# A change to a kernel

A Trainium2 kernel in Tile. Each change is traced through the code before it is run; then its result is given, and at the end why.

## The inputs

From the reference program:

~~~python
D_MODEL = 1024
BATCH = 1
SEQ = 128
DEPTH = 2
DEC_BATCH = 1
DEC_SEQ = 512
PAST_LEN = 128
GRID_W = 64
HEAD_DIM = 64
NA_HEADS = 4
NA_WIN_R = 8
NA_WIN_C = 16
MLA_HEADS = 4
MLA_NOPE = 64
MLA_ROPE = 32
MLA_V = 64
MLA_Q_RANK = 192
MLA_KV_RANK = 128
SWA_HEADS = 4
SWA_KV_HEADS = 2
SWA_WINDOW = 128
SWA_BLOCK = 128
POOL_WINDOWS = (2, 4, 8, 16)
POOL_GROUP = 64
N_POOL = len(POOL_WINDOWS)
POOL_WIDTH = N_POOL * POOL_GROUP
BRANCH_W = 256
N_BRANCH = 4
D_FF = 2752
CONV_W = 3
Q_BLOCK = 128
ROPE_BASE = 10000.0
EPS = 1e-6
NEG_INF = -1e30
ATT_SCALE = HEAD_DIM ** -0.5
MLA_SCALE = (MLA_NOPE + MLA_ROPE) ** -0.5
IN_A = 3 * NA_HEADS * HEAD_DIM
IN_B = MLA_Q_RANK + MLA_KV_RANK + MLA_ROPE
IN_C = (SWA_HEADS + 2 * SWA_KV_HEADS) * HEAD_DIM
IN_D = POOL_WIDTH
IN_DIM = IN_A + IN_B + IN_C + IN_D
kernel_name = 'hybrid_diffusion_prefix_trunk_step'
~~~

The reference program's inputs, by name, type and shape:

~~~text
x_prompt: float32 [1, 128, 1024]
x_sample: float32 [1, 512, 1024]
cache_na_k: float32 [1, 2, 128, 4, 64]
cache_na_v: float32 [1, 2, 128, 4, 64]
cache_mla_ckv: float32 [1, 2, 128, 128]
cache_mla_krope: float32 [1, 2, 128, 32]
cache_swa_k: float32 [1, 2, 128, 2, 64]
cache_swa_v: float32 [1, 2, 128, 2, 64]
c: float32 [1, 1024]
c_ctx: float32 [1024]
w_mod: float32 [2, 1024, 6144]
b_mod: float32 [2, 6144]
g_attn_pre: float32 [2, 1024]
g_attn_post: float32 [2, 1024]
g_ffn_pre: float32 [2, 1024]
g_ffn_post: float32 [2, 1024]
w_in: float32 [2, 1024, 1888]
w_gate: float32 [2, 1024, 4096]
b_gate: float32 [2, 4096]
na_rpb: float32 [2, 4, 15, 31]
mla_q_norm: float32 [2, 192]
mla_w_uq: float32 [2, 192, 384]
mla_kv_norm: float32 [2, 128]
mla_w_ukv: float32 [2, 128, 512]
swa_sink: float32 [2, 4]
pool_w: float32 [2, 4, 64, 64]
pool_scale: float32 [2, 256]
w_branch: float32 [2, 4, 256, 1024]
w_out: float32 [2, 1024, 1024]
ffn_w_up: float32 [2, 1024, 5504]
ffn_conv: float32 [2, 3, 5504]
ffn_w_down: float32 [2, 2752, 1024]
~~~

## The kernel

This version passes the check below. Parts that the changes do not touch are left out, as marked.

~~~python
import numpy as np
import concourse.bacc as bacc
import concourse.bass as bass
import concourse.tile as tile
from concourse import mybir
from concourse.bass_utils import run_bass_kernel_spmd
F32 = mybir.dt.float32
F32R = mybir.dt.float32r
AF = mybir.ActivationFunctionType
ALU = mybir.AluOpType
PSUM = bass.MemoryType.PSUM
DRAM = bass.MemoryType.DRAM
AX = mybir.AxisListType.X
D = 1024
# ... lines 15 to 17 left out
TOK = 640
# ... lines 19 to 21 left out
MLA_SCALE = 96.0 ** -0.5
# ... lines 23 to 33 left out
C_ID, C_J, C_COSC, C_SINC, C_COSB, C_SINB, C_WIN, C_TP, C_TN, C_COR, C_INV = np.cumsum(
    [0, 128, 128, 256, 256, 128, 128, 64, 128, 128, 32]).tolist()
C_N = C_INV + 2
def constants():
# ... lines 38 to 42 left out
    def rope(half, pos):
        inv = f(10000.0) ** (-np.arange(half, dtype=f) / f(half))
        ang = pos.astype(f)[:, None] * inv.astype(f)[None, :]
        return np.cos(ang).astype(f), np.sin(ang).astype(f)
    t = np.arange(512)
    for half, c0, s0 in ((16, C_COSC, C_SINC), (8, C_COSB, C_SINB)):
        cr, sr = rope(half, t // 64)
        cc, sc = rope(half, t % 64)
        cos = np.concatenate([cr, cr, cc, cc], 1)
        sin = np.concatenate([-sr, sr, -sc, sc], 1)
        w = 4 * half
        for tab, o in ((cos, c0), (sin, s0)):
# ... lines 55 to 58 left out
    out[:, C_WIN:C_WIN + 64] = np.where((w >= start) & (w < start + 16), 0.0, NEG)
    i, j = p[:, None], p[None, :]
    out[:, C_TP:C_TP + 128] = np.where(j >= i, 0.0, NEG)
    out[:, C_TN:C_TN + 128] = np.where(j <= i, 0.0, NEG)
    for tile_i in range(2):
        for g in range(2):
            win = (2, 4, 8, 16)[tile_i * 2 + g]
            rows = slice(64 * g, 64 * g + 64)
# ... lines 67 to 76 left out
class Kernel:
    def __init__(self, nc, tc, i, o, cst, depth=DEPTH):
        self.nc, self.tc, self.i, self.o, self.depth = nc, tc, i, o, depth
        self.cst_dram = cst
        self.uid = 0
    def pool(self, name, bufs=1, space=None, side=None):
# ... lines 83 to 87 left out
        return self.tc.tile_pool(name=name, bufs=bufs, reuse_waits="tile", **kw)
    def t(self, pool, shape, tag, dt=F32, bufs=None):
        self.uid += 1
        kw = {} if bufs is None else {'bufs': bufs}
        return pool.tile(list(shape), dt, tag=tag, name=f"{tag}_{self.uid}", **kw)
    def ps(self, tag):
        return self.t(self.psp, [128, 512], tag, bufs=PSB[tag])
    def unit(self, src, a, b):
        nc = self.nc
        n = a * b
# ... lines 98 to 104 stand in the diff
    def split(self, hi, lo, src, scale=None):
        nc = self.nc
        if scale is None:
            nc.scalar.copy(hi, src)
            nc.vector.tensor_tensor(out=lo, in0=src, in1=hi.bitcast(F32), op=ALU.subtract)
        else:
            nc.scalar.mul(hi, src, scale)
            nc.vector.scalar_tensor_tensor(out=lo, in0=src, scalar=scale, in1=hi.bitcast(F32),
                                           op0=ALU.mult, op1=ALU.subtract)
    def row(self, n):
        return self.t(self.st, [128, 128], "row", bufs=1)[:n]
    def transpose(self, out, in_, ident):
        self.nc.tensor.transpose(out, in_, ident)
    def run(self):
        nc, tc = self.nc, self.tc
        from contextlib import ExitStack
        with ExitStack() as es:
            es.enter_context(nc.allow_low_precision("operands split exactly into two float32r parts"))
            self.psp = es.enter_context(self.pool("psum", space=PSUM))
            self.cp = es.enter_context(self.pool("const"))
            self.st = es.enter_context(self.pool("stat"))
# ... lines 126 to 129 left out
            self.cst = self.t(self.cp, [128, C_N], "cst")
            nc.scalar.dma_start(out=self.cst, in_=self.cst_dram)
            self.ident = self.cst[:, C_ID:C_ID + 128]
            self.J = self.cst[:, C_J:C_J + 128]
# ... lines 134 to 136 left out
            self.xin.append(self.i['x_prompt'][0])
            self.hT = self.t(self.hp, [128, 2, KT, TOK], "hT", F32R)
            self.acc = self.t(self.hp, [128, KT * TOK], "acc")
# ... lines 140 to 144 left out
            with self.pool("start", bufs=8) as sp:
# ... lines 146 to 149 left out
                for t in range(NT):
                    if t:
                        nc.sync.dma_start(out=x[:, t, :], in_=self.xin[t])
                    junk = self.t(self.hp, [128, 2, 1280], "yx", bufs=2)[:, 0, :D]
# ... lines 154 to 159 left out
    def cond(self):
# ... lines 161 to 165 left out
        nc.scalar.activation(th, rows, AF.Tanh, scale=0.5)
        nc.vector.scalar_tensor_tensor(out=th, in0=th, scalar=1.0, in1=rows, op0=ALU.add, op1=ALU.mult)
        ps = self.ps("tr")
        self.transpose(ps[:, :16], th, self.ident[:16, :16])
        self.sc = self.t(self.cp, [128, KT, 2], "silu_c")
        nc.vector.tensor_scalar(self.sc, ps[:, :16].rearrange("p (s k) -> p k s", s=2), 0.5, None,
                                op0=ALU.mult)
    def params(self, l):
        nc, i = self.nc, self.i
        L = {'l': l}
# ... lines 176 to 185 left out
        ps = self.ps("tr")
# ... lines 187 to 196 left out
        sink = self.t(self.cp, [128, 4], f"sink{l}")
# ... lines 198 to 219 left out
            ps = self.ps("tr")
# ... lines 221 to 223 left out
    def mod_units(self, l, start=None):
        nc, i = self.nc, self.i
        L = self.lay[l]
        for b in range(3):
            ps = self.ps("py")
            for k in range(KT):
                w = self.t(self.wp if start is None or b else start, [128, 2048], "w")
                nc.sync.dma_start(out=w, in_=i['w_mod'][l, 128 * k:128 * k + 128, b * 2048:b * 2048 + 2048])
                for g in range(4):
                    nc.tensor.matmul(ps[32 * g:32 * g + 2, :], lhsT=self.sc[:, k, :],
                                     rhs=w[:, 512 * g:512 * g + 512], start=k == 0, stop=k == KT - 1,
                                     tile_position=(0, 32 * g))
# ... lines 236 to 238 left out
    def mod_rows(self, l, b, ps, start):
        nc = self.nc
        L = self.lay[l]
# ... lines 242 to 254 left out
        tr = self.ps("tr")
        for k in range(4):
            self.transpose(tr[:, 128 * k:128 * k + 128], rows[:, 128 * k:128 * k + 128], self.ident)
        tv = tr.rearrange("p (b g r) -> p g b r", b=4, g=4)
# ... lines 259 to 268 left out
    def mod_gate(self, l, half):
        nc, i = self.nc, self.i
        L = self.lay[l]
# ... lines 272 to 275 left out
        bias = i['b_mod'][l, (3 * half + 2) * D:(3 * half + 3) * D].rearrange("(k p) -> k p", p=128)
# ... lines 277 to 292 left out
        nc.scalar.activation(junk, xt, AF.Square, accum_out=ss)
        r = self.rstd(ss, D)
        nc.vector.tensor_scalar(y, xt, r, None, op0=ALU.mult)
    def modulate(self, t, y, f, L, half):
# ... lines 297 to 300 left out
        for q in range(2):
            ps = self.ps("tr")
            pv = ps.rearrange("p (k n) -> p k n", k=4)
# ... lines 304 to 327 left out
    def nat(self, ps, t, units, n, c0=0):
# ... lines 329 to 333 left out
        for hi, lo in units:
            for a in range(hi.shape[1]):
# ... lines 336 to 338 left out
                nc.tensor.matmul(ps, lhsT=hT[:, 1, kk, c], rhs=hi[:, a, c0:c0 + n], start=False, stop=last)
# ... lines 340 to 348 left out
    def sweep(self, weights_outer, parts, offs):
        nc = self.nc
        n = len(parts)
        def step(ps, q, o):
            lh, ll, hi, lo = parts[q]
            c = slice(o, o + 128)
# ... lines 355 to 357 left out
        if weights_outer:
            pss = [self.ps("mm" if t < 3 else "sc") for t in range(NT)]
# ... lines 360 to 365 left out
                ps = self.ps("mm")
# ... lines 367 to 369 left out
    def win(self, l, c0, n, a):
        src = self.i['w_in'][l, :, c0:c0 + n].rearrange("(k p) n -> p k n", p=128)
        return [self.unit(src[:, a * u:a * u + a, :], a, n) for u in range(KT // a)]
    def attention_phase(self, l, mod, units):
        nc, i, tc = self.nc, self.i, self.tc
        L = self.lay[l]
# ... lines 376 to 378 left out
        with self.pool("att_r", side="right") as ap:
            self.ap, self.lp = ap, lp
            C = self.proj_c(l, units)
            yD = self.mixer_d(l)
            A = self.proj_a(l)
# ... lines 384 to 388 left out
            with tc.issue_after(self.anchor):
                self.taps(l)
                if l + 1 < self.depth:
                    self.lay.append(self.params(l + 1))
            left.__exit__(None, None, None)
            self.gates(l, 0, yA, mod, (0, 0, 0, 0, 0, 1, 2, 2))
            left = self.pool("out_l", side="left")
            lp = left.__enter__()
            self.mT = self.t(lp, [128, 2, KT, TOK], "mT", F32R)
            self.gates(l, 1, yB, mod, (2, 2, 2, 2, 1, 1, 1, 0), last=True)
            if l == 0:
                for half in range(2):
                    self.mod_gate(l, half)
        with self.pool("out_r", side="right") as rp:
# ... lines 403 to 418 stand in the diff
            cos = cos.unsqueeze(1).to_broadcast([128, 2, 2, w])
        else:
            o3, t3, x3 = [v.rearrange("p (h d) -> p h d", d=w) for v in (out, tmp, x)]
            cos = cos.to_broadcast([128, heads, w])
        nc.vector.tensor_tensor(out=o3, in0=x3, in1=cos, op=ALU.mult)
        sin = self.cst[:, sin0 + t * w:sin0 + t * w + w].rearrange("p (a b d) -> p a b d", a=2, b=2)
        t4 = tmp.rearrange("p (h a b d) -> p h a b d", a=2, b=2, d=half)
        x4 = x.rearrange("p (h a b d) -> p h a b d", a=2, b=2, d=half)
        for b in range(2):
            nc.vector.tensor_tensor(out=t4[:, :, :, b, :], in0=x4[:, :, :, 1 - b, :],
                                    in1=sin[:, :, b, :].unsqueeze(1).to_broadcast([128, heads, 2, half]), op=ALU.mult)
        nc.vector.tensor_tensor(out=o3, in0=o3, in1=t3, op=ALU.add)
    def units_c(self, l):
        return self.win(l, NC0, 256, 4), self.win(l, NC0 + 256, 256, 4)
    def proj_c(self, l, units):
        nc, i, lp = self.nc, self.i, self.lp
        q_u, kv_u = units
        B = self.t(lp, [128, 3328], "cb")
# ... lines 437 to 443 stand in the diff
            pq, pk = self.ps("mm"), self.ps("mm")
            self.nat(pq[:, :256], t, q_u, 256)
# ... lines 446 to 453 stand in the diff
            nc.scalar.copy(v[:, 1 + t, :], pk[:, 128:256])
            tr = self.ps("tr")
            tv = tr.rearrange("p (k n) -> p k n", k=4)
            for k in range(3):
                self.transpose(tv[:, k, :], s[:, 128 * k:128 * k + 128], self.ident)
            nc.vector.tensor_scalar(qT[:, :, 128 * t:128 * t + 128], tv[:, 0:2, :], 0.125, None, op0=ALU.mult)
            o = 128 + 128 * t if t < 4 else 768
            nc.scalar.copy(kT[:, o:o + 128], tv[:, 2, :])
            if t == 4:
                nc.scalar.dma_start(out=self.o[6][0, l].rearrange("t h d -> t (h d)"), in_=s[:, 256:384])
                nc.scalar.dma_start(out=self.o[7][0, l].rearrange("t h d -> t (h d)"), in_=v[:, 5, :])
        tr = self.ps("tr")
        self.transpose(tr[:, :128], ck[:, :128], self.ident)
        self.anchor = nc.scalar.copy(kT[:, 0:128], tr[:, :128]).ins
        nc.vector.tensor_copy(kT[:, 640:768], tr[:, :128])
        return qT, kT, v
    def proj_a(self, l):
        nc, i, lp = self.nc, self.i, self.lp
        S = self.t(lp, [128, 17 * 256], "slab", bufs=2)
        qT = S[:, 0:1280].rearrange("p (a n) -> p a n", a=2)
        kT = S[:, 1280:2816].rearrange("p (a n) -> p a n", a=2)
# ... lines 475 to 477 left out
        ck = self.stage()
        nc.scalar.dma_start(out=ck[:, :256], in_=i['cache_na_k'][0, l].rearrange("t h d -> t (h d)"))
        nc.scalar.dma_start(out=v[:, 5, :], in_=i['cache_na_v'][0, l].rearrange("t h d -> t (h d)"))
        for t in range(NT):
            pv = self.ps("mm")
            self.nat(pv[:, :256], t, v_u, 256)
            nc.scalar.copy(v[:, t, :], pv[:, :256])
        nc.scalar.dma_start(out=self.o[3][0, l].rearrange("t h d -> t (h d)"), in_=v[:, 4, :])
        for t in range(NT):
            pq = self.ps("mm")
            self.nat(pq[:, :256], t, q_u, 256)
            s = self.stage()
            nc.scalar.copy(s[:, :256], pq[:, :256])
            tr = self.ps("tr")
            tv = tr.rearrange("p (k n) -> p k n", k=4)
            for k in range(2):
                self.transpose(tv[:, k, :], s[:, 128 * k:128 * k + 128], self.J if t < 4 else self.ident)
            nc.vector.tensor_scalar(qT[:, :, 128 * t:128 * t + 128], tv[:, 0:2, :], 0.125, None, op0=ALU.mult)
        for m in range(2):
            u = self.win(l, 256 + 128 * m, 128, 8)[0]
            for o, n in CH:
                pk = self.ps("mm")
                self.tposed(pk[:, :n], u, (o, n))
                nc.scalar.copy(kT[:, m, o:o + n], pk[:, :n])
        tr = self.ps("tr")
        for m in range(2):
            self.transpose(tr[:, 128 * m:128 * m + 128], ck[:, 128 * m:128 * m + 128], self.ident)
            self.transpose(tr[:, 256 + 128 * m:384 + 128 * m], kT[:, m, 512:640], self.ident)
        nc.scalar.copy(kT[:, :, 640:768], tr[:, :256].rearrange("p (a n) -> p a n", a=2))
        s = self.stage()
        nc.vector.tensor_copy(s[:, :256], tr[:, 256:512])
        nc.scalar.dma_start(out=self.o[2][0, l].rearrange("t h d -> t (h d)"), in_=s[:, :256])
        return qT, kT, v
    def mixer_d(self, l):
        nc, i, lp = self.nc, self.i, self.lp
        L = self.lay[l]
        S = self.t(lp, [128, 17 * 256], "slab", bufs=2)
# ... lines 515 to 524 left out
        for m in range(2):
# ... lines 526 to 529 left out
            pk = self.ps("mm")
            self.tposed(pk[:, :384], u, CH[0])
            nc.scalar.copy(x[:, 8:392], pk[:, :384])
            pk = self.ps("mm")
            self.tposed(pk[:, :256], u, CH[1])
            nc.scalar.copy(x[:, 392:520], pk[:, :128])
            nc.scalar.copy(x[:, 528:656], pk[:, 128:256])
            def add(out, a, j0, j1, dm, dpl, p0=0):
                nc.vector.tensor_tensor(out=out[p0:, j0:j1], in0=a[p0:, j0 - dm:j1 - dm],
                                        in1=a[p0:, j0 + dpl:j1 + dpl], op=ALU.add)
            if m == 0:
                add(sa, x, 1, 664, 1, 0)
                add(sb, sa, 2, 663, 1, 1, 64)
                nc.scalar.copy(sb[0:64, 8:656], sa[0:64, 8:656])
                s = sb
            else:
                add(sa, x, 1, 664, 1, 0)
                add(sb, sa, 2, 663, 1, 1)
                add(sa, sb, 4, 661, 2, 2)
                add(sb, sa, 8, 657, 4, 4, 64)
                nc.scalar.copy(sb[0:64, 8:656], sa[0:64, 8:656])
                s = sb
            for o, st, k in ((8, 520, 0), (512, 136, 8)):
                for e in range(2):
                    v = s[:, o + st * e:o + st * e + 8]
                    nc.vector.tensor_tensor(out=v, in0=v, in1=self.cst[:, C_COR + 16 * m + k:C_COR + 16 * m + k + 8],
                                            op=ALU.mult)
            nc.vector.scalar_tensor_tensor(out=dl[m], in0=s[:, 8:656], scalar=self.cst[:, C_INV + m:C_INV + m + 1],
                                           in1=x[:, 8:656], op0=ALU.mult, op1=ALU.subtract)
            sc = L['pscale'][:, m:m + 1]
            for o, n, d0 in ((0, 512, 0), (512, 128, 520)):
                pk = self.ps("sc")
                nc.tensor.matmul(pk[:, :n], lhsT=pw[:, m, :], rhs=dl[m][:, d0:d0 + n], start=True, stop=True)
                nc.scalar.activation(y[:, 0, m, o:o + n], pk[:, :n], AF.Copy, scale=sc)
# ... lines 564 to 602 stand in the diff
        nm, den = self.stat(nh, "nm"), self.stat(nh, "den")
        for g in groups:
            sc = self.ps("sc").rearrange("p (h n) -> p h n", h=4)
            for j, h in enumerate(g):
                sv[h] = sc[:, j, :]
                nc.tensor.matmul(sv[h], lhsT=q_of(h), rhs=k_of(h), start=True, stop=True)
            nc.vector.tensor_reduce(nm[:, g[0]:g[-1] + 1:max(1, g[-1] - g[0])], sc[:, :len(g), :], axis=AX, op=ALU.max,
                                    negate=sink is None)
        if sink is not None:
            nc.vector.tensor_tensor(out=nm, in0=nm, in1=sink, op=ALU.max)
# ... lines 613 to 634 stand in the diff
        nc.vector.tensor_tensor(out=e, in0=sink, in1=nm, op=ALU.add)
        nc.scalar.activation(e, e, AF.Exp)
        nc.vector.tensor_tensor(out=den, in0=den, in1=e, op=ALU.add)
    def att_c(self, l, C):
        nc = self.nc
        qT, kT, v = C
        L = self.lay[l]
        sink = L['sink']
        y = self.new_y()
# ... lines 644 to 676 stand in the diff
        nc.gpsimd.memset(z, 0.0)
        nc.scalar.dma_start(out=z[:, 48:79], in_=i['na_rpb'][l].rearrange("h r c -> (h r) c"))
# ... lines 679 to 693 stand in the diff
        qT, kT, v = A
        with self.tc.issue_after(self.anchor):
            zd = self.bias_tables(l)
# ... lines 697 to 735 stand in the diff
        L = self.lay[l]
        B = self.t(lp, [128, 3328], "cb")
        cqT = B[:96, 0:1280].rearrange("p (a n) -> p a n", a=2)
        ckT = B[:, 1280:2048]
        krT = B[96:128, 0:768]
        wq = B[:96, 2048:2816].rearrange("p (a n) -> p a n", a=2)
        wkv = B[:, 2816:3328]
        nc.scalar.dma_start(out=wq, in_=i['mla_w_uq'][l].rearrange("(a p) n -> p a n", p=96))
        for q in range(2):
            nc.scalar.dma_start(out=wkv[:, 256 * q:256 * q + 256].rearrange("p (h d) -> p h d", h=4),
# ... lines 746 to 750 left out
        for t in range(NT + 1):
            s = self.stage()
            ss = self.stat(2, "ss2")
            junk = self.t(self.ap, [128, TOK], "P", bufs=2)
            if t < NT:
                pb = self.ps("mm")
                self.nat(pb[:, :352], t, units, 352)
                src = pb
                nc.scalar.activation(junk[:, :192], pb[:, :192], AF.Square, scale=192.0 ** -0.5, accum_out=ss[:, 0:1])
            else:
                src = self.t(self.ap, [128, TOK], "P", bufs=2)
                nc.scalar.dma_start(out=src[:, 192:320], in_=i['cache_mla_ckv'][0, l])
                nc.scalar.dma_start(out=src[:, 320:352], in_=i['cache_mla_krope'][0, l])
                nc.gpsimd.memset(ss[:, 0:1], 1.0)
            nc.scalar.activation(junk[:, 192:320], src[:, 192:320], AF.Square, scale=128.0 ** -0.5,
                                 accum_out=ss[:, 1:2])
            r = self.rstd(ss, 1.0)
            if t < NT:
# ... lines 769 to 775 stand in the diff
                raw = self.t(self.ap, [128, TOK], "P", bufs=2)
                nc.scalar.copy(raw[:, :160], src[:, 192:352])
                nc.scalar.dma_start(out=self.o[4][0, l], in_=raw[:, :128])
                nc.scalar.dma_start(out=self.o[5][0, l], in_=raw[:, 128:160])
            tr = self.ps("tr")
            tv = tr.rearrange("p (k n) -> p k n", k=4)
            c = slice(128 * t, 128 * t + 128)
            self.transpose(tv[:, 0, :], s[:, 192:320], self.ident)
            self.transpose(tv[:, 1, :], s[:, 224:352], self.ident)
            if t < NT:
                for a in range(2):
                    self.transpose(tv[:96, 2 + a, :], s[:, 96 * a:96 * a + 96], self.ident)
                nc.scalar.copy(cqT[:, :, c], tv[:96, 2:4, :])
            nc.scalar.copy(ckT[:, c], tv[:, 0, :])
            nc.vector.tensor_copy(krT[:, c], tv[96:128, 1, :])
        y = self.new_y()
        vB = None
        for g in range(2):
            S = self.t(lp, [128, 17 * 256], "slab", bufs=2)
            qT = S[:96, 0:1280].rearrange("p (a n) -> p a n", a=2)
            kT = S[:96, 1280:2816].rearrange("p (a n) -> p a n", a=2)
            if g == 0:
                vB = S[:, 2816:4352].rearrange("p (k n) -> p k n", k=6)
                for k in range(6):
                    pk = self.ps("sc")
                    nc.tensor.matmul(pk[:, :256], lhsT=ckT[:, 128 * k:128 * k + 128], rhs=wkv[:, 256:512],
                                     start=True, stop=True)
                    self.anchor = nc.scalar.copy(vB[:, k, :], pk[:, :256]).ins
            for o, n in ((0, 512), (512, 256)):
                pk = self.ps("sc")
                nc.tensor.matmul(pk[:, :n], lhsT=wkv[:, 128 * g:128 * g + 128], rhs=ckT[:, o:o + n], start=True, stop=True)
                nc.scalar.copy(kT[0:64, 0, o:o + n], pk[0:64, :n])
                nc.vector.tensor_copy(kT[0:64, 1, o:o + n], pk[64:128, :n])
            nc.vector.tensor_copy(out=kT[64:96], in_=krT.unsqueeze(1).to_broadcast([32, 2, 768]))
            for t in range(NT):
                pk = self.ps("sc")
                for a in range(2):
                    nc.tensor.matmul(pk[:, :192], lhsT=cqT[:, a, 128 * t:128 * t + 128], rhs=wq[:, a, 192 * g:192 * g + 192],
                                     start=a == 0, stop=a == 1)
                s = self.stage()
                nc.scalar.copy(s[:, :192], pk[:, :192])
                if t < 4:
                    rp = self.stage()
# ... lines 819 to 837 stand in the diff
                    nc.tensor.matmul(s0, lhsT=q, rhs=kT[:, h, 0:512], start=True, stop=True)
                    nc.tensor.matmul(s1[:, :128], lhsT=q, rhs=kT[:, h, 640:768], start=True, stop=True)
                    m2, nm = self.stat(2, "m2"), self.stat(1, "nm1")
# ... lines 841 to 860 stand in the diff
                    next(fill, None)
            u = self.unit(i['w_gate'][l, :, br * D + 128 * m:br * D + 128 * m + 128].rearrange("(k p) n -> p k n", p=128),
                          KT, 128)
            for o, n in CH:
                pg = self.ps("mm")
                self.tposed(pg[:, :n], u, (o, n))
                th = self.t(self.ap, [128, 384], "th", bufs=2)
                nc.scalar.activation(th[:, :n], pg[:, :n], AF.Tanh, scale=0.5, bias=L['bh'][:, 8 * br + m:8 * br + m + 1])
                pb = self.ps("mm")
                cs = slice(o, o + n)
                ms = slice(128 * m, 128 * m + 128)
                for a in range(2):
                    hi, lo = wb[a]
# ... lines 874 to 877 left out
                if first:
                    nc.vector.scalar_tensor_tensor(out=mg, in0=th[:, :n], scalar=1.0, in1=pb[:, :n], op0=ALU.add,
                                                   op1=ALU.mult)
                else:
                    nc.vector.scalar_tensor_tensor(out=th[:, :n], in0=th[:, :n], scalar=1.0, in1=pb[:, :n],
                                                   op0=ALU.add, op1=ALU.mult)
                    nc.vector.tensor_tensor(out=mg, in0=mg, in1=th[:, :n], op=ALU.add)
                if last:
                    self.split(self.mT[:, 0, m, cs], self.mT[:, 1, m, cs], mg, 0.5)
    def chain(self, x, src, r, dst):
        nc = self.nc
        nc.vector.scalar_tensor_tensor(out=x[:, 0, :D], in0=src, scalar=r, in1=x[:, 0, :D], op0=ALU.mult, op1=ALU.add)
        nc.scalar.dma_start(out=dst, in_=x[:, 0, :D])
    def out_phase(self, l, rp):
        nc, i = self.nc, self.i
        L = self.lay[l]
        G = self.gains(l, 0, rp, "gain", 512, 4)
        yb = self.acc[:, :NT * D].rearrange("p (t n) -> p t n", t=NT)
        ss = self.t(self.st, [128, NT, 2], "fss")
        x_src = self.xin if l == 0 else self.lay[l - 1]['x2']
        for half in range(2):
            units = [self.unit(i['w_out'][l, 256 * u:256 * u + 256, 512 * half:512 * half + 512].rearrange(
                "(a p) n -> p a n", p=128), 2, 512) for u in range(4)]
            hs = slice(512 * half, 512 * half + 512)
# ... lines 902 to 904 left out
            for t, ps in enumerate(pss):
                Gt = G[0 if t < 4 else 1][half]
                junk = self.t(rp, [128, 512], "junk", bufs=2)
                nc.scalar.activation(junk, ps, AF.Square, accum_out=ss[:, t, half:half + 1])
                nc.vector.tensor_tensor(out=yb[:, t, hs], in0=ps, in1=Gt, op=ALU.mult)
                if half == 1:
                    s1 = self.stat(1, "ss")
                    nc.gpsimd.tensor_tensor(out=s1, in0=ss[:, t, 0:1], in1=ss[:, t, 1:2], op=ALU.add)
                    r = self.rstd(s1, D)
                    x = self.t(self.hp, [128, 2, 1280], "yx", bufs=2)
                    nc.scalar.dma_start(out=x[:, 0, :D], in_=x_src[t])
                    self.chain(x, yb[:, t, :], r, L['x1'][t])
                    self.prenorm(t, x, L, 1)
    def ffn_phase(self, l):
        nc, i = self.nc, self.i
        L = self.lay[l]
# ... lines 921 to 944 left out
        for _ in mod:
# ... lines 946 to 952 left out
    def up_pair(self, l, ks):
        nc, i = self.nc, self.i
        L = self.lay[l]
# ... lines 956 to 970 left out
                ps = self.ps("mm")
# ... lines 972 to 1003 left out
    def unit_pair(self, w):
        nc = self.nc
        raw = self.t(self.rawp, [128, 1024], "raw", bufs=2)
        rv = raw.rearrange("p (a b) -> p a b", b=128)
# ... lines 1008 to 1013 left out
    def down(self, l, g, f0, gts):
        nc, i = self.nc, self.i
        L = self.lay[l]
# ... lines 1017 to 1022 left out
        for half in range(2):
            hs = slice(512 * half, 512 * half + 512)
# ... lines 1025 to 1038 left out
            for t, ps in enumerate(pss):
# ... lines 1040 to 1050 left out
                if half == 1:
                    s1 = self.stat(1, "ss")
# ... lines 1053 to 1061 left out
        raw = self.t(self.rawp, [128, 1024], "raw", bufs=2)
# ... lines 1063 to 1069 left out
def build(nc, tc, ins, outs, cst, depth=DEPTH):
# ... lines 1071 to 1073 left out
def kernel(**inputs):
# ... lines 1075 to 1080 left out
    cst = constants()
# ... lines 1082 to 1088 left out
~~~

## The check

Each version is built for the chip and then run in the instruction-level simulator with its race detector on. The run must end, and the outputs must be finite and agree with the reference within bounds. A version can fail by a data race, a semaphore race, a deadlock, NaN or inf, wrong values, a read of memory that it has not written, or a refusal by the build. The simulator fills memory that was never written with NaN and refuses most reads of bytes that still belong to an earlier tile. Tile gives a tile its slot at its first write; tiles of one tag take their slots in the order in which the code first writes them, while other ready work may be reordered; a deadlock over slots is found when the kernel is built. The race detector takes semaphore waits and drains, with what follows from them, as order. Queue order serves between TensorE's matmuls and transposes, except in the row-tile case below; on another engine it does not order a compute instruction's write after an earlier compute instruction's read, whatever the distance. It also counts as data races, when nothing orders them, two engines on one PSUM bank and 32-partition quadrant, reads included; two matmuls from different row tiles of one tiling mode into one bank and quadrant; and two Pool instructions in which different Q7 cores both read or both write the same 16 partitions, the cores being counted from each operand's start partition. A wait on an engine's compute instruction covers its earlier compute instructions. Most reads of SBUF or PSUM bytes last written under another tensor's name are refused, padding included.

## Change 1, to the kernel above

~~~diff
--- before.py
+++ after.py
@@ -98,7 +98,11 @@
         raw = self.t(self.rawp, [128, 1024], "raw", bufs=2)
         rv = raw[:, :n].rearrange("p (a b) -> p a b", b=b)
         w = self.t(self.wp, [128, 2, 1024], "w", F32R)
-        nc.sync.dma_start(out=rv, in_=src)
+        if isinstance(src, list):
+            for j, x in enumerate(src):
+                nc.sync.dma_start(out=rv[64 * j:64 * j + 64], in_=x)
+        else:
+            nc.sync.dma_start(out=rv, in_=src)
         self.split(w[:, 0, :n], w[:, 1, :n], raw[:, :n])
         v = w[:, :, :n].rearrange("p s (a b) -> p s a b", b=b)
         return v[:, 0], v[:, 1]
@@ -403,16 +407,15 @@
             self.out_phase(l, rp)
         left.__exit__(None, None, None)
     def stage(self, n=384):
-        return self.t(self.ap, [128, 384], "stg", bufs=3)
+        return self.t(self.ap, [128, 384], "stg", bufs=2)
     def new_y(self):
         return self.t(self.hp, [128, 2, 2, TOK], "yx", F32R, bufs=2)
     def pair_order(self, x):
         return x.rearrange("p (b a d) -> p a b d", a=2, b=2)
-    def rope(self, out, x, heads, half, t, cos0, sin0, paired=False):
+    def rope(self, out, x, heads, half, t, cos0, sin0, tmp, paired=False):
         nc = self.nc
         w = 4 * half
         cos = self.cst[:, cos0 + t * w:cos0 + t * w + w].unsqueeze(1)
-        tmp = self.stage()[:, :heads * w]
         if paired:
             o3, t3 = self.pair_order(out), tmp.rearrange("p (a b d) -> p a b d", a=2, b=2)
             x3 = x.rearrange("p (a b d) -> p a b d", a=2, b=2)
@@ -437,7 +440,7 @@
         qT = B[:, 0:1280].rearrange("p (a n) -> p a n", a=2)
         kT = B[:, 1280:2176]
         v = B[:, 2176:2944].rearrange("p (k n) -> p k n", k=6)
-        ck = self.stage()
+        ck = self.probs()
         nc.scalar.dma_start(out=ck[:, :128], in_=i['cache_swa_k'][0, l].rearrange("t h d -> t (h d)"))
         nc.scalar.dma_start(out=v[:, 0, :], in_=i['cache_swa_v'][0, l].rearrange("t h d -> t (h d)"))
         for t in range(NT):
@@ -446,8 +449,9 @@
             self.nat(pk[:, :256], t, kv_u, 256)
             s = self.stage()
             if t < 4:
-                self.rope(s[:, :256], pq[:, :256], 4, 16, t, C_COSC, C_SINC, paired=True)
-                self.rope(s[:, 256:384], pk[:, :128], 2, 16, t, C_COSC, C_SINC)
+                tmp = self.stage()
+                self.rope(s[:, :256], pq[:, :256], 4, 16, t, C_COSC, C_SINC, tmp[:, :256], paired=True)
+                self.rope(s[:, 256:384], pk[:, :128], 2, 16, t, C_COSC, C_SINC, tmp[:, 256:384])
             else:
                 nc.scalar.copy(self.pair_order(s[:, :256]), pq[:, :256].rearrange("p (a b d) -> p a b d", a=2, b=2))
                 nc.vector.tensor_copy(s[:, 256:384], pk[:, :128])
@@ -564,39 +568,32 @@
                 nc.vector.scalar_tensor_tensor(out=y[:, 1, m, o:o + n], in0=pk[:, :n], scalar=sc,
                                                in1=y[:, 0, m, o:o + n].bitcast(F32), op0=ALU.mult, op1=ALU.subtract)
         return y
-    def pv(self, P, blocks, vs, out):
+    def attend(self, P, rc, blocks, v_of, py, perm):
         nc = self.nc
         n = len(blocks)
-        pt = self.t(self.ap, [128, 5, 128], "pt", bufs=2)
-        for g in range(0, n, 4):
-            m = min(4, n - g)
-            tr = self.ps("tr")
-            tv = tr.rearrange("p (k n) -> p k n", k=4)
+        m = min(4, n)
+        for j in range(2):
+            nc.vector.tensor_scalar(P[j][:, :128 * n], P[j][:, :128 * n], rc[:, j:j + 1], None, op0=ALU.mult)
+        pt = self.t(self.ap, [128, 2, 5, 128], "pt", bufs=1)
+        for j in range(2):
+            tv = self.ps("tr").rearrange("p (k n) -> p k n", k=4)
             for k in range(m):
-                b = blocks[g + k]
-                self.transpose(tv[:, k, :], P[:, 128 * b:128 * b + 128], self.ident)
-            e = nc.scalar.copy if g == 0 else nc.vector.tensor_copy
-            e(pt[:, g:g + m, :], tv[:, :m, :])
+                self.transpose(tv[:, k, :], P[j][:, 128 * k:128 * k + 128], perm)
+            (nc.vector.tensor_copy if j else nc.scalar.copy)(pt[:, j, :m, :], tv[:, :m, :])
+        if n > 4:
+            tv = self.ps("tr").rearrange("p (k n) -> p k n", k=4)
+            for j in range(2):
+                self.transpose(tv[:, j, :], P[j][:, 512:640], perm)
+            nc.scalar.copy(pt[:, :, 4, :], tv[:, :2, :])
         for k in range(n):
-            nc.tensor.matmul(out, lhsT=pt[:, k, :], rhs=vs[k], start=k == 0, stop=k == n - 1)
-    def finish(self, py, den, nh, t, y, k0, perm):
-        nc = self.nc
-        rc = self.t(self.st, [128, nh], "rc", bufs=3)
-        nc.vector.reciprocal(rc, den)
-        yn = self.t(self.ap, [128, 512], "yn", bufs=1)[:, :64 * nh]
-        nc.vector.tensor_tensor(out=yn.rearrange("p (h d) -> p h d", d=64),
-                                in0=py[:, :64 * nh].rearrange("p (h d) -> p h d", d=64),
-                                in1=rc.unsqueeze(2).to_broadcast([128, nh, 64]), op=ALU.mult)
-        tr = self.ps("tr")
-        m = nh // 2
-        tv = tr[:, :128 * m].rearrange("p (k n) -> p k n", k=m)
-        for k in range(m):
-            self.transpose(tv[:, k, :], yn[:, 128 * k:128 * k + 128], perm)
-        c = slice(128 * t, 128 * t + 128)
-        self.split(y[:, 0, k0:k0 + m, c], y[:, 1, k0:k0 + m, c], tv)
+            for j in range(2):
+                nc.tensor.matmul(py[64 * j:64 * j + 64, :], lhsT=v_of(j, blocks[k]), rhs=pt[:, j, k, :], start=k == 0,
+                                 stop=k == n - 1, tile_position=(0, 64 * j))
+    def probs(self):
+        return self.t(self.ap, [128, TOK], "P", bufs=2)
     def stat(self, n, tag):
         return self.t(self.st, [128, n], tag, bufs=3)
-    def ctx_heads(self, q_of, k_of, v_of, groups, scale, sink, y, k0):
+    def ctx_heads(self, q_of, k_of, v_of, groups, place, scale, sink, y, k0):
         nc = self.nc
         nh = sum(len(g) for g in groups)
         sv = {}
@@ -613,22 +610,28 @@
             nc.vector.tensor_scalar(nm, nm, -1.0, None, op0=ALU.mult)
         elif scale != 1.0:
             nc.vector.tensor_scalar(nm, nm, scale, None, op0=ALU.mult)
-        P = self.t(self.ap, [128, TOK], "P", bufs=2)
+        P = self.probs()
+        pv = P[:, :128 * nh].rearrange("p (h n) -> p h n", h=nh)
         for h in range(nh):
-            nc.scalar.activation(P[:, 128 * h:128 * h + 128], sv[h], AF.Exp, bias=nm[:, h:h + 1], scale=scale,
+            nc.scalar.activation(pv[:, h, :], sv[h], AF.Exp, bias=nm[:, h:h + 1], scale=scale,
                                  accum_out=den[:, h:h + 1])
         if sink is not None:
             self.sink_den(den, nm, sink, nh)
-        tr = self.ps("tr")
-        tv = tr.rearrange("p (k n) -> p k n", k=4)
+        rc = self.stat(nh, "rc")
+        nc.vector.reciprocal(rc, den)
+        nc.vector.tensor_tensor(out=pv, in0=pv, in1=rc.unsqueeze(2).to_broadcast([128, nh, 128]), op=ALU.mult)
+        tv = self.ps("tr").rearrange("p (k n) -> p k n", k=4)
         for h in range(nh):
-            self.transpose(tv[:, h, :], P[:, 128 * h:128 * h + 128], self.ident)
-        pt = self.t(self.ap, [128, 5, 128], "pt", bufs=2)
+            self.transpose(tv[:, h, :], pv[:, h, :], self.ident)
+        pt = self.t(self.ap, [128, 2, 5, 128], "pt", bufs=1).rearrange("p a b n -> p (a b) n")
         nc.scalar.copy(pt[:, :nh, :], tv[:, :nh, :])
-        py = self.ps("py")
-        for h in range(nh):
-            nc.tensor.matmul(py[:, 64 * h:64 * h + 64], lhsT=pt[:, h, :], rhs=v_of(h), start=True, stop=True)
-        self.finish(py, den, nh, 4, y, k0, self.ident)
+        m = nh // 2
+        py = self.ps("py")[:, :128 * m].rearrange("p (a n) -> p a n", a=m)
+        for h in sorted(range(nh), key=place):
+            a, j = place(h)
+            nc.tensor.matmul(py[64 * j:64 * j + 64, a, :], lhsT=v_of(h), rhs=pt[:, h, :], start=True, stop=True,
+                             tile_position=(0, 64 * j))
+        self.split(y[:, 0, k0:k0 + m, 512:640], y[:, 1, k0:k0 + m, 512:640], py)
     def sink_den(self, den, nm, sink, nh):
         nc = self.nc
         e = self.stat(nh, "se")
@@ -644,33 +647,37 @@
         spans = ((0, 384), (0, 512), (256, 512), (384, 384))
         vblk = ((0, 1, 2), (0, 1, 2, 3), (2, 3, 4, 0), (3, 4, 0))
         masks = (((256, 1),), ((128, 0), (384, 1)), ((0, 0), (256, 1)), ((0, 0),))
-        self.ctx_heads(lambda h: self._qc(qT, h, 4), lambda h: kT[64 * (h // 2):64 * (h // 2) + 64, 768:896],
-                       lambda h: v[:, 5, 64 * (h // 2):64 * (h // 2) + 64], ((0, 1), (2, 3)), 1.0,
-                       sink, y, 0)
-        for t in range(4):
-            k0, n = spans[t]
+        qc = lambda h, t: qT[64 * (h // 2):64 * (h // 2) + 64, h % 2, 128 * t:128 * t + 128]
+        self.ctx_heads(lambda h: qc(h, 4), lambda h: kT[64 * (h // 2):64 * (h // 2) + 64, 768:896],
+                       lambda h: v[:, 5, 64 * (h // 2):64 * (h // 2) + 64], ((0, 1), (2, 3)),
+                       lambda h: (h % 2, h // 2), 1.0, sink, y, 0)
+        for a in range(2):
+            sk = sink[:, a::2]
             py = self.ps("py")
-            nm, den = self.stat(4, "nm"), self.stat(4, "den")
-            Ps = []
-            for h in range(4):
-                b = 64 * (h // 2)
-                sc = self.ps("sc")
-                nc.tensor.matmul(sc[:, :n], lhsT=self._qc(qT, h, t), rhs=kT[b:b + 64, k0:k0 + n], start=True, stop=True)
-                for o, w in masks[t]:
-                    c0 = C_TN if w else C_TP
-                    nc.vector.tensor_tensor(out=sc[:, o:o + 128], in0=sc[:, o:o + 128],
-                                            in1=self.cst[:, c0:c0 + 128], op=ALU.add)
-                nc.vector.tensor_reduce(nm[:, h:h + 1], sc[:, :n], axis=AX, op=ALU.max)
-                nc.vector.tensor_scalar(nm[:, h:h + 1], nm[:, h:h + 1], sink[:, h:h + 1], -1.0, op0=ALU.max,
-                                        op1=ALU.mult)
-                P = self.t(self.ap, [128, TOK], "P", bufs=2)
-                nc.scalar.activation(P[:, :n], sc[:, :n], AF.Exp, bias=nm[:, h:h + 1], accum_out=den[:, h:h + 1])
-                self.pv(P, range(n // 128), [v[:, q, b:b + 64] for q in vblk[t]], py[:, 64 * h:64 * h + 64])
-            self.sink_den(den, nm, sink, 4)
-            self.finish(py, den, 4, t, y, 0, self.ident)
+            for t in range(4):
+                k0, n = spans[t]
+                nm, den, rc = self.stat(2, "nm"), self.stat(2, "den"), self.stat(2, "rc")
+                scs = [self.ps("sc") for _ in range(2)]
+                P = []
+                for j in range(2):
+                    nc.tensor.matmul(scs[j][:, :n], lhsT=qc(a + 2 * j, t), rhs=kT[64 * j:64 * j + 64, k0:k0 + n],
+                                     start=True, stop=True)
+                for j, sc in enumerate(scs):
+                    for o, w in masks[t]:
+                        c0 = C_TN if w else C_TP
+                        nc.vector.tensor_tensor(out=sc[:, o:o + 128], in0=sc[:, o:o + 128],
+                                                in1=self.cst[:, c0:c0 + 128], op=ALU.add)
+                    nc.vector.tensor_reduce(nm[:, j:j + 1], sc[:, :n], axis=AX, op=ALU.max)
+                    nc.vector.tensor_scalar(nm[:, j:j + 1], nm[:, j:j + 1], sk[:, j:j + 1], -1.0, op0=ALU.max,
+                                            op1=ALU.mult)
+                    P.append(self.probs())
+                    nc.scalar.activation(P[j][:, :n], sc[:, :n], AF.Exp, bias=nm[:, j:j + 1], accum_out=den[:, j:j + 1])
+                self.sink_den(den, nm, sk, 2)
+                nc.vector.reciprocal(rc, den)
+                self.attend(P, rc, vblk[t], lambda j, b: v[:, b, 64 * j:64 * j + 64], py[:, 128 * t:128 * t + 128],
+                            self.ident)
+            self.split(y[:, 0, a, :512], y[:, 1, a, :512], py)
         return y
-    def _qc(self, qT, h, t):
-        return qT[64 * (h // 2):64 * (h // 2) + 64, h % 2, 128 * t:128 * t + 128]
     def bias_tables(self, l):
         nc, i = self.nc, self.i
         z = self.row(60)
@@ -679,15 +686,16 @@
         zd = self.t(self.dp, [4, 15, 128], f"zd{l}")
         nc.scalar.dma_start(out=zd.rearrange("h r c -> (h r) c"), in_=z)
         return zd
-    def bias(self, zd, h):
-        nc = self.nc
-        T = self.t(self.ap, [128, 14, 64], "T", bufs=1)
-        for g in range(2):
-            base = zd[h, 1 - g:15 - g, 0:64]
-            src = bass.AP(base.tensor, base.offset, [[1, 64], [128, 14], [1, 64]])
-            nc.scalar.dma_start(out=T[64 * g:64 * g + 64], in_=src)
+    def bias(self, zd, g):
+        nc = self.nc
+        T = self.t(self.ap, [128, 28, 64], "T", bufs=1)
+        for j in range(2):
+            for e in range(2):
+                base = zd[2 * g + j, 1 - e:15 - e, 0:64]
+                src = bass.AP(base.tensor, base.offset, [[1, 64], [128, 14], [1, 64]])
+                nc.scalar.dma_start(out=T[64 * e:64 * e + 64, 14 * j:14 * j + 14, :], in_=src)
         nc.vector.tensor_tensor(out=T, in0=T,
-                                in1=self.cst[:, C_WIN:C_WIN + 64].unsqueeze(1).to_broadcast([128, 14, 64]), op=ALU.add)
+                                in1=self.cst[:, C_WIN:C_WIN + 64].unsqueeze(1).to_broadcast([128, 28, 64]), op=ALU.add)
         return T
     def att_a(self, l, A):
         nc = self.nc
@@ -697,39 +705,36 @@
         y = self.new_y()
         hs = lambda h: slice(64 * (h % 2), 64 * (h % 2) + 64)
         self.ctx_heads(lambda h: qT[hs(h), h // 2, 512:640], lambda h: kT[hs(h), h // 2, 512:640],
-                       lambda h: v[:, 4, 64 * h:64 * h + 64], ((0, 2), (1, 3)), 1.0, None, y, 0)
+                       lambda h: v[:, 4, 64 * h:64 * h + 64], ((0, 2), (1, 3)), lambda h: (h // 2, h % 2), 1.0,
+                       None, y, 0)
         for g in range(2):
-            yns = self.t(self.ap, [128, 512], "yn", bufs=1)
-            for h in (2 * g, 2 * g + 1):
-                T = self.bias(zd, h)
-                for t in range(4):
-                    q = qT[hs(h), g, 128 * t:128 * t + 128]
-                    s0, s1 = self.ps("sc"), self.ps("sc")
-                    nc.tensor.matmul(s0, lhsT=q, rhs=kT[hs(h), g, 0:512], start=True, stop=True)
-                    nc.tensor.matmul(s1[:, :128], lhsT=q, rhs=kT[hs(h), g, 640:768], start=True, stop=True)
-                    m0, nm = self.stat(1, "m0"), self.stat(1, "nm1")
-                    P = self.t(self.ap, [128, TOK], "P", bufs=2)
-                    nc.vector.tensor_reduce(m0, s1[:, :128], axis=AX, op=ALU.max)
-                    nc.vector.tensor_tensor_reduce(
-                        out=P[:, :512], in0=s0, in1=T[:, 6 - 2 * t:14 - 2 * t, :].rearrange("p a b -> p (a b)"),
-                        scale=1.0, scalar=m0, op0=ALU.add, op1=ALU.max, accum_out=nm)
-                    nc.vector.tensor_scalar(nm, nm, -1.0, None, op0=ALU.mult)
-                    d = self.stat(2, "d2")
-                    nc.scalar.activation(P[:, :512], P[:, :512], AF.Exp, bias=nm, accum_out=d[:, 0:1])
-                    nc.scalar.activation(P[:, 512:640], s1[:, :128], AF.Exp, bias=nm, accum_out=d[:, 1:2])
-                    den = self.stat(1, "den1")
-                    nc.vector.tensor_tensor(out=den, in0=d[:, 0:1], in1=d[:, 1:2], op=ALU.add)
-                    py = self.ps("py")
-                    self.pv(P, range(5), [v[:, k, 64 * h:64 * h + 64] for k in (0, 1, 2, 3, 5)], py[:, :64])
-                    rc = self.stat(1, "rc1")
-                    nc.vector.reciprocal(rc, den)
-                    yn = yns[:, 128 * t:128 * t + 128]
-                    nc.vector.tensor_scalar(yn[:, 64 * (h % 2):64 * (h % 2) + 64], py[:, :64], rc, None, op0=ALU.mult)
-                    if h % 2 == 1:
-                        tr = self.ps("tr")
-                        self.transpose(tr[:, :128], yn, self.J)
-                        c = slice(128 * t, 128 * t + 128)
-                        self.split(y[:, 0, g, c], y[:, 1, g, c], tr[:, :128])
+            T = self.bias(zd, g)
+            py = self.ps("py")
+            for t in range(4):
+                nm, den, rc, m0 = self.stat(2, "nm"), self.stat(2, "den"), self.stat(2, "rc"), self.stat(2, "m0")
+                P = []
+                for k0, n in ((640, 128), (0, 512)):
+                    scs = [self.ps("sc")[:, :n] for _ in range(2)]
+                    for j, sc in enumerate(scs):
+                        nc.tensor.matmul(sc, lhsT=qT[hs(j), g, 128 * t:128 * t + 128], rhs=kT[hs(j), g, k0:k0 + n],
+                                         start=True, stop=True)
+                    for j, sc in enumerate(scs):
+                        if k0:
+                            P.append(self.probs())
+                            nc.vector.tensor_reduce(m0[:, j:j + 1], sc, axis=AX, op=ALU.max)
+                            nc.scalar.copy(P[j][:, 512:640], sc)
+                        else:
+                            o = 14 * j + 6 - 2 * t
+                            nc.vector.tensor_tensor_reduce(
+                                out=P[j][:, :512], in0=sc, in1=T[:, o:o + 8, :].rearrange("p a b -> p (a b)"),
+                                scale=1.0, scalar=m0[:, j:j + 1], op0=ALU.add, op1=ALU.max, accum_out=nm[:, j:j + 1])
+                nc.vector.tensor_scalar(nm, nm, -1.0, None, op0=ALU.mult)
+                for j in range(2):
+                    nc.scalar.activation(P[j], P[j], AF.Exp, bias=nm[:, j:j + 1], accum_out=den[:, j:j + 1])
+                nc.vector.reciprocal(rc, den)
+                self.attend(P, rc, (0, 1, 2, 3, 5), lambda j, b: v[:, b, 128 * g + 64 * j:128 * g + 64 * j + 64],
+                            py[:, 128 * t:128 * t + 128], self.J)
+            self.split(y[:, 0, g, :512], y[:, 1, g, :512], py)
         return y
     def att_b(self, l):
         nc, i, lp = self.nc, self.i, self.lp
@@ -769,7 +774,7 @@
                 nc.vector.tensor_scalar(s[:, :192], src[:, :192], r[:, 0:1], None, op0=ALU.mult)
             nc.vector.tensor_scalar(s[:, 192:320], src[:, 192:320], r[:, 1:2], None, op0=ALU.mult)
             if t < 4:
-                self.rope(s[:, 320:352], src[:, 320:352], 1, 8, t, C_COSB, C_SINB)
+                self.rope(s[:, 320:352], src[:, 320:352], 1, 8, t, C_COSB, C_SINB, s[:, 352:384])
             else:
                 nc.vector.tensor_copy(s[:, 320:352], src[:, 320:352])
             if t == 4:
@@ -819,19 +824,20 @@
                     x = s[:, :192].rearrange("p (h d) -> p h d", d=96)[:, :, 64:96]
                     xr = rp[:, 0:64].rearrange("p (h d) -> p h d", d=32)
                     nc.gpsimd.tensor_copy(out=xr, in_=x)
-                    self.rope(rp[:, 64:128], rp[:, 0:64], 2, 8, t, C_COSB, C_SINB)
+                    self.rope(rp[:, 64:128], rp[:, 0:64], 2, 8, t, C_COSB, C_SINB, rp[:, 128:192])
                     nc.gpsimd.tensor_copy(out=x, in_=rp[:, 64:128].rearrange("p (h d) -> p h d", d=32))
                 tr = self.ps("tr")
                 tv = tr.rearrange("p (k n) -> p k n", k=4)
                 for a in range(2):
                     self.transpose(tv[:96, a, :], s[:, 96 * a:96 * a + 96], self.ident)
                 nc.vector.tensor_copy(qT[:, :, 128 * t:128 * t + 128], tv[:96, 0:2, :])
-            self.ctx_heads(lambda h: qT[:, h, 512:640], lambda h: kT[:, h, 512:640],
-                           lambda h: vB[:, 4, 128 * g + 64 * h:128 * g + 64 * h + 64], ((0, 1),), MLA_SCALE, None, y, g)
+            vh = lambda j, b: vB[:, b, 128 * g + 64 * j:128 * g + 64 * j + 64]
+            self.ctx_heads(lambda h: qT[:, h, 512:640], lambda h: kT[:, h, 512:640], lambda h: vh(h, 4), ((0, 1),),
+                           lambda h: (0, h), MLA_SCALE, None, y, g)
+            py = self.ps("py")
             for t in range(4):
-                py = self.ps("py")
-                den = self.stat(2, "den")
-                d = self.stat(4, "d4")
+                den, rc, d = self.stat(2, "den"), self.stat(2, "rc"), self.stat(4, "d4")
+                P = []
                 for h in range(2):
                     q = qT[:, h, 128 * t:128 * t + 128]
                     s0, s1 = self.ps("sc"), self.ps("sc")
@@ -841,20 +847,25 @@
                     nc.vector.tensor_reduce(m2[:, 0:1], s0, axis=AX, op=ALU.max)
                     nc.vector.tensor_reduce(m2[:, 1:2], s1[:, :128], axis=AX, op=ALU.max)
                     nc.vector.tensor_scalar(nm, m2[:, 0:1], m2[:, 1:2], -MLA_SCALE, op0=ALU.max, op1=ALU.mult)
-                    P = self.t(self.ap, [128, TOK], "P", bufs=2)
-                    nc.scalar.activation(P[:, :512], s0, AF.Exp, bias=nm, scale=MLA_SCALE, accum_out=d[:, 2 * h:2 * h + 1])
-                    nc.scalar.activation(P[:, 512:640], s1[:, :128], AF.Exp, bias=nm, scale=MLA_SCALE,
+                    P.append(self.probs())
+                    nc.scalar.activation(P[h][:, :512], s0, AF.Exp, bias=nm, scale=MLA_SCALE,
+                                         accum_out=d[:, 2 * h:2 * h + 1])
+                    nc.scalar.activation(P[h][:, 512:640], s1[:, :128], AF.Exp, bias=nm, scale=MLA_SCALE,
                                          accum_out=d[:, 2 * h + 1:2 * h + 2])
-                    self.pv(P, range(5), [vB[:, k, 128 * g + 64 * h:128 * g + 64 * h + 64] for k in (0, 1, 2, 3, 5)],
-                            py[:, 64 * h:64 * h + 64])
                 d2 = d.rearrange("p (h s) -> p h s", s=2)
                 nc.vector.tensor_tensor(out=den, in0=d2[:, :, 0], in1=d2[:, :, 1], op=ALU.add)
-                self.finish(py, den, 2, t, y, g, self.ident)
+                nc.vector.reciprocal(rc, den)
+                self.attend(P, rc, (0, 1, 2, 3, 5), vh, py[:, 128 * t:128 * t + 128], self.ident)
+            self.split(y[:, 0, g, :512], y[:, 1, g, :512], py)
         return y
     def gates(self, l, br, y, fill=None, counts=(), first=False, last=False):
         nc, i = self.nc, self.i
         L = self.lay[l]
-        wb = [self.unit(i['w_branch'][l, br, 128 * a:128 * a + 128, :].unsqueeze(1), 1, D) for a in range(2)]
+        src = i['w_branch'][l, br]
+        if br == 2:
+            wb = [self.unit([src[64 * h:64 * h + 64, :].unsqueeze(1) for h in (a, a + 2)], 1, D) for a in range(2)]
+        else:
+            wb = [self.unit(src[128 * a:128 * a + 128, :].unsqueeze(1), 1, D) for a in range(2)]
         for m in range(KT):
             if fill is not None:
                 for _ in range(counts[m]):
~~~

### Trace

1. The diff, hunk by hunk.
- `unit`: a list source becomes two DMAs into 64-partition halves of `raw`.
- `stage`: tag `stg` goes from 3 to 2 slots. `rope` takes `tmp` from its caller.
- `proj_c`: `ck` moves to tag `P`; one `tmp` stage tile serves both ropes.
- `pv`/`finish` become `attend`: P is scaled, transposed to `pt` [128,2,5,128] (1 slot), and multiplied into `py[64j:64j+64]` at `tile_position=(0, 64*j)`.
- `ctx_heads`: same output form, with `place`.
- `att_c`: loops a, t, j, with sink columns `a::2`.
- `bias`/`att_a`: T is [128,28,64]; two heads run together.
- `att_b`: rope tmp inside `s` and `rp`; one `py` over four t.
- `gates`: branch 2 gathers rows of heads a and a+2.

2. Can two `stg` slots starve? In `proj_c` trip t=0, rope's first multiply writes `s`, then `tmp` is written: two tiles. Trip 1's `s` waits for the release of one of them. Trip 4 has no `tmp`. In `proj_a`, `ck` stays until the last transposes, and each loop trip needs one `s`, released by its two transposes; slots come from a free pool, so `ck` holds one and five `s` tiles reuse the other. The final `s` fits too. `att_b`'s q loop holds `s` and `rp`, exactly two, and neither waits for a third. No cycle.

3. Do the new tmp areas overlap live data? `proj_c`: 4·64=256 columns, then 2·64=128 at 256:384. `att_b`: `s[:, 352:384]` is 32 columns for one head; the transposes read up to 352. `rp[:, 128:192]` is 64 for two heads, beside 0:64 and 64:128. All are disjoint and written by the rope before being read.

4. Tag `P` has two slots. In `proj_c` only `ck` uses it, until its transpose. The `att_b` first loop holds junk and raw at t=4, junk and src at t=5. `attend` holds P[0], P[1]; the next t's P[0] waits for this t's transposes, which depend on nothing of the next t. In `att_a` the next t's 128-wide `sc` tiles need a P slot for their ACT copy, again released by the earlier transposes. The dependency runs backwards in t only.

5. Space per partition in `ap`: `stg` loses 384·4=1536 B, `yn` loses 2048 B, T gains 14·64·4=3584 B; pt was 2·2560 and is 1·5120. The net is 0. In `st`, tags `rc1`, `den1`, `d2` go, and `m0` goes from one column to two. No growth that threatens the limit.

6. Do the accumulation groups in `py` spoil each other? For att_a, t=0, k=0: j=0 with `start` writes partitions 0–63, columns 0–127; j=1 writes 64–127. The Trainium skill's PSUM page says `first_mm` clears bits over the whole bank, but only in the quadrants written. So j=1 clears quadrants 2–3 and leaves j=0's open group in 0–1. k=1..4 accumulate. At t=1 the start clears bits over columns 0–127 as well, yet that group has ended and its data stays. At t=3 columns 384–511 complete 512. `ctx_heads` uses single-matmul groups at columns 128a, so nothing is still to be added.

7. Row tiles: the QK matmuls of j=0 and j=1 use operand partitions 0–63 and 64–127. Could they meet in a bank? `scs` is two separate `sc` tiles, each [128,512] fp32, one full bank. In `ctx_heads` a group shares one tile: att_c (0,1) has `h//2`=0 for both, att_a (0,2) has `h%2`=0 for both; one row tile per bank. The `py` matmuls have K=128, row tile 0 only, and differ by column tile. Slot reuse passes through readers of the earlier product.

8. Two engines on one bank: in `att_a` DVE `tensor_reduce` and ACT `copy` both read the same `sc`. Tile serializes a same-bank pair of two engines within a tensor. In `split(…, py)`, DVE also reads `hi`, which ACT's copy writes, so ACT's read of `py` precedes DVE's. The PSB counts are in a left-out line; simultaneous need is two `sc`, one `tr` at a time and one `py`, and `sweep` already takes two `sc` together.

9. Layout of y. A: place (h//2, h%2) gives row 128a+64j = 64h, matching contiguous `w_branch` rows. C: place (h%2, h//2), so block a, half j holds head a+2j; `for h in (a, a+2)` loads the same rows. `qc(a+2*j, t)` gives partition 64j, block a; k and v use half j; `sink[:, a::2]` gives columns a, a+2. B: v columns 128g+64j, block g. Each DMA source [64,1,1024] matches `rv[64j:64j+64]`, and both halves are written before `split`.

10. att_a's order of queries: q is reversed by J for t<4, formerly undone by transposing `yn` with J. Now P is transposed with J, so out = P.T @ J has keys as rows and queries in natural order. `ctx_heads` and the others use `ident`; their q is not reversed. Product: lhsT=v [128 keys, 64], rhs=[128 keys, 128 queries] gives [64, 128], which is y's transposed form.

11. att_a's softmax: the copy fills P 512:640, the fused reduce fills 0:512 and starts its max from `m0[:, j]`. Exp over all 640 gives `den` in one accumulation. T index for j=1: t=0 → 20:28, t=3 → 14:22; within 28. The four DMAs fill both 64-partition halves of 14j:14j+14, matching the old offsets by `e`. Every byte of T and P is written before use.

12. pt: att_c n=3 reads k=0..2, all copied with m=3; n=5 also reads k=4, filled by the third copy from `tv[:, :2]`. One slot only delays the next trip until the matmuls end. `rc` columns are written whole by `reciprocal`. For PSUM inputs, each DVE instruction has at most one. Matmul operands stay fp32, and fp32 with a column tile is the form `mod_units` uses; output partition 64 equals column position 64, as the Trainium skill's TensorE page asks.

13. Removed names: `_qc`, `pv`, `finish` have no printed caller left; all three `rope` calls pass `tmp`.

14. Weighing: no fault was followed to an end. The riskiest access is the interleaved pair of open groups in one `py` bank, closed by `tile_position=(0, 64*j)` with outputs in disjoint quadrants; next is the C head order, closed by `for h in (a, a+2)`. The forecast is that the version passes, with remaining doubt over left-out lines and the builder's handling of 64-column tiles.

Verdict before the run: it passes the check (chance of passing: 83 in 100).

### Result

The version passed the check.

## Why change 1 passed

A near version deadlocked:

~~~text
DeadlockException: Deadlock detected!
Tile row_784_4413 (needed by I-4414, InstMemset from kernel.py::216) is waiting for a slot of tag 'row' of pool 'stat' (bufs=1); all of that tag's slots are held by row_330_2316.
Tile w_116_798 (needed by I-800, InstTensorCopy from kernel.py::112) is waiting for a slot of tag 'w' of pool 'w' (bufs=5); all of that tag's slots are held by w_110_721, w_38_190, w_40_195, w_42_200, w_44_205.
Tile raw_124_882 (needed by I-884, InstDMACopy from kernel.py::105) is waiting for a slot of tag 'raw' of pool 'raw' (bufs=2); all of that tag's slots are held by raw_115_797, raw_122_877.
[cut]
~~~

From that version to this one:

~~~diff
--- before.py
+++ after.py
@@ -441,5 +441,5 @@
         kT = B[:, 1280:2176]
         v = B[:, 2176:2944].rearrange("p (k n) -> p k n", k=6)
-        ck = self.stage()
+        ck = self.probs()
         nc.scalar.dma_start(out=ck[:, :128], in_=i['cache_swa_k'][0, l].rearrange("t h d -> t (h d)"))
         nc.scalar.dma_start(out=v[:, 0, :], in_=i['cache_swa_v'][0, l].rearrange("t h d -> t (h d)"))
~~~

The place most likely to break is the two-slot `stg` tag in `proj_c`. With `bufs=2`, a rotary trip needs two stage tiles at once: `s`, written by rope's first multiply, then `tmp`. `tmp` is not released until both ropes are done, nor `s` until its transposes are. `ck` also lives across the whole loop. The line `ck = self.probs()` keeps it right, since it puts `ck` in tag `P`, which nothing else in `proj_c` uses.

The near version had `ck = self.stage()` there. `ck` and `s` then take both slots and `tmp` waits. `ck` is freed only by `self.transpose(tr[:, :128], ck[:, :128], self.ident)`, whose `tr` tile is first written after the loop's `tr` tiles, because tiles of one tag are first written in code order. Those transposes need the finished `s`, which needs `tmp`. That closes the cycle.

The rule, live tiles of a tag may not exceed its slots when each release waits on the next, follows from the code and the stated Tile behaviour. The printed message names only `row`, `w` and `raw` as stuck; the `stg` wait is likely in the cut part, and those three are likely work stalled behind it. The `ck` line is the only difference.

The trace in hindsight. The forecast was right. Steps 2 and 4 decided it: step 2 counted `s` and `tmp` as "two tiles", and step 4 put `ck` in `P`. Neither said that a third stage tile would close a cycle, and step 14 named the `py` bank and the head order as riskiest instead.

Step 13 is false: "all three `rope` calls pass `tmp`". There are four, two in `proj_c` and two in `att_b`, and all four pass it.

Step 8 rested on left-out `PSB` counts, and step 14 left doubt about left-out lines and 64-column tiles. The pass settles both for the builder and simulator; a chip run was not run.

To carry over. When a change cuts a tag's slots, count every tile of that tag alive together, including one loaded before a loop and read only after it, and check whether its release sits behind another tag's first-write order.
